# A change to a kernel

A Trainium2 kernel in Tile. Each change is traced through the code before it is run; then its result is given, and at the end why.

## The inputs

From the reference program:

~~~python
D_MODEL = 1024
BATCH = 1
SEQ = 256
DEPTH = 2
CONV_W = D_MODEL // 4
CONV_WIDTH = 31
DIFF_HEADS = 4
DIFF_HD = D_MODEL // 16
DIFF_VD = 2 * DIFF_HD
DN_HEADS = 4
DN_HD = D_MODEL // 16
DN_CONV = 5
DN_CHUNK = 64
Q_BLOCK = 128
ROPE_THETA = 10000.0
MIX_WIDTH = CONV_W + DIFF_HEADS * DIFF_VD + DN_HEADS * DN_HD
D_FF = 11 * D_MODEL // 4
N_EXPERTS = 8
TOP_K = 2
D_FF_EXPERT = 7 * D_MODEL // 2
N_DENSE = (DEPTH + 1) // 2
N_MOE = DEPTH // 2
DEEPNORM_ALPHA = (2 * DEPTH) ** 0.25
DEEPNORM_BETA = (8 * DEPTH) ** -0.25
LN_EPS = 1e-5
PROJ_SIZES = (2 * CONV_W,
              DIFF_HEADS * 2 * DIFF_HD,
              DIFF_HEADS * 2 * DIFF_HD,
              DIFF_HEADS * DIFF_VD,
              3 * DN_HEADS * DN_HD,
              DN_HEADS * DN_HD,
              2 * DN_HEADS,
              2 * DN_HEADS)
PROJ_DIM = sum(PROJ_SIZES)
DEPTH_2 = 1
GRID_W = 64
N_HEADS = 8
N_KV_HEADS = 2
HEAD_DIM = 64
GQA_GROUP = N_HEADS // N_KV_HEADS
LRU_BLOCKS = 8
LRU_C = 8.0
def setup_inputs(seed=0):
    out = dict(first_inputs(seed))
    for name, value in second_inputs(seed + 1).items():
        if name != "x":
            out[name + "_2"] = value
    return out
def setup_inputs(seed=0):
    import zlib
    import numpy as np
    out = dict(_drawn_inputs(seed))
    spreads = {}
    factors = {'conv_dw_b': 2.954,
     'conv_ln_g': 5.244,
     'conv_ln_b': 4.141,
     'diff_subln_g': 4.656,
     'dn_norm_g': 8.0,
     'norm1_g_2': 3.325,
     'q_norm_g_2': 25.804,
     'k_norm_g_2': 29.026,
     'ba_f_2': 64.0,
     'bx_f_2': 33.913,
     'ba_b_2': 64.0,
     'bx_b_2': 46.804,
     'norm2_g_2': 14.404,
     'up_conv_b_2': 29.499,
     'final_g_2': 7.941,
     'lru_conv_b_2': 7.78}
    for name, (base, spread) in spreads.items():
        noise = np.random.default_rng([zlib.crc32(name.encode()), seed]).standard_normal(out[name].shape)
        drawn = base * np.exp(spread * noise) if base else spread * noise
        out[name] = __import__('jax').numpy.asarray(drawn.astype(out[name].dtype))
    for name, factor in factors.items():
        out[name] = (out[name] * factor).astype(out[name].dtype)
    return out
~~~

## The kernel

This version passes the check below. Parts that the changes do not touch are left out, as marked.

~~~python
import math
from contextlib import ExitStack, nullcontext
import numpy as np
import concourse.bass as bass
import concourse.tile as tile
from concourse import mybir
from concourse._compat import with_exitstack
F32 = mybir.dt.float32
F32R = mybir.dt.float32r
I32 = mybir.dt.int32
AF = mybir.ActivationFunctionType
OP = mybir.AluOpType
AX = mybir.AxisListType
PSUM = bass.MemoryType.PSUM
S = 256
D = 1024
P = 128
# ... lines 18 to 28 left out
WIDE = 192
MORE = 3
KT = D // P
ALPHA = 4.0 ** 0.25
LN_EPS = 1e-5
UNIT = 4 * 272
CONST_COLS = {}
def constants():
# ... lines 37 to 39 left out
    same = half[:, None] == half[None, :]
    m = np.arange(64)
    out = []
    def put(name, a):
# ... lines 44 to 84 left out
class K:
    def __init__(self, tc, ctx, a):
        self.tc, self.ctx, self.a = tc, ctx, a
        self.nc = tc.nc
        self.V, self.A, self.G, self.T = self.nc.vector, self.nc.scalar, self.nc.gpsimd, self.nc.tensor
        self.const = self.pool("const", 1)
        self.wp = self.pool("wp", 1)
        self.xp = self.pool("xp", 1)
        self.ps = ctx.enter_context(tc.tile_pool(name="ps", bufs=1, space=PSUM))
        self.n = 0
        self.chunk = 0
        self.raws = [(self.wp, 3)]
# ... lines 97 to 104 left out
    def pool(self, name, bufs):
        return self.ctx.enter_context(self.tc.tile_pool(name=name, bufs=bufs))
# ... lines 107 to 111 left out
    def c(self, name, pat=None, **kw):
        o, n = CONST_COLS[name]
        a, b, t = [x for x in self.cst if x[0] <= o < x[1]][-1]
        ap = t[:, o - a:o - a + n]
        return ap.rearrange(pat, **kw) if pat else ap
    def bank(self, tag="mm", bufs=None):
        self.n += 1
        bufs = bufs or 4
        return self.ps.tile([P, 512], F32, tag=tag, name=f"{tag}{self.n}", bufs=bufs)
    def load(self, ap, n=4096):
        src = self.raws[self.chunk % len(self.raws)]
        self.chunk += 1
        raw = src[0].tile([P, 4096], F32, tag="raw", name=f"raw{self.chunk}", bufs=src[1]) if isinstance(src, tuple) else src
        self.nc.sync.dma_start(raw[:, :n], ap)
        return raw
    def split(self, src, shape, H=None, L=None, eng=None):
        self.n += 1
        hold = None
        if H is None:
            a, b = shape
            if self.hold:
                eng, hold = self.hold.pop(0)
            H = self.wp.tile([P, UNIT], F32R, tag="wH", name=f"wH{self.n}", bufs=4)[:, :a * b].rearrange(
                "p (a b) -> p a b", a=a)
            L = self.wp.tile([P, UNIT], F32R, tag="wL", name=f"wL{self.n}", bufs=4)[:, :a * b].rearrange(
                "p (a b) -> p a b", a=a)
        self.A.copy(H, src)
        with self.tc.issue_after(hold.ins) if hold else nullcontext():
            (eng or self.V).tensor_tensor(L, src, H.bitcast(F32), OP.subtract)
        return H, L
    def mm3(self, out, lh, ll, rh, rl, start, stop):
        self.T.matmul(out, lhsT=lh, rhs=rh, start=start, stop=False)
        self.T.matmul(out, lhsT=lh, rhs=rl, start=False, stop=False)
        return self.T.matmul(out, lhsT=ll, rhs=rh, start=False, stop=stop)
    def transpose(self, out, in_):
        n = in_.shape[0]
        self.tlast = self.T.transpose(out, in_, self.c("ident")[:n, :n])
    def rsqrt(self, out, src, scale, eps):
        self.V.tensor_scalar(out, src, scale, eps, op0=OP.mult, op1=OP.add)
        n = out.shape[1]
        return self.G.tensor_tensor(out, out, self.half_neg.to_broadcast([P, n]), OP.pow)
    def to_T(self, xn, HT, LT, width=D, t=None, tag="mm"):
# ... lines 154 to 157 left out
        else:
            for k in range(0, width // P, m):
# ... lines 160 to 165 left out
                last = self.V.tensor_tensor(LT[o], v, HT[o].bitcast(F32), OP.subtract)
# ... lines 167 to 170 left out
    def load_x(self, xT, xH, xL):
        for i in range(2):
            ks = slice(i * 4, i * 4 + 4)
# ... lines 174 to 180 left out
    def copy(self, name, out, in_):
        e = self.step(name)
        (e.copy if e is self.A else e.tensor_copy)(out, in_)
    def scale(self, name, out, in_, by):
        e = self.step(name)
        e.mul(out, in_, by) if e is self.A else e.tensor_scalar(out, in_, by, None, op0=OP.mult)
    def proj_T2(self, b, src, xH, xL, pat=None):
        for j in range(2):
            H, L = self.split(src[:, :, j * P:j * P + P], (KT, P), eng=self.unit_eng(pat))
            for k in range(KT):
                last = self.mm3(b[:, j * 256:j * 256 + 256], H[:, k], L[:, k], xH[:, k, :], xL[:, k, :], k == 0,
                                k == KT - 1)
        return last
    def proj_nat(self, outs, src, m, xH, xL, k0=0, first=0, last=KT - 1, pat=None):
        n, N = src.shape[1:]
        for j0 in range(0, n, m):
            H, L = self.split(src[:, j0:j0 + m], (m, N), eng=self.unit_eng(pat))
# ... lines 198 to 202 left out
    def layer_norm(self, r, t, g, b, add=None):
        V = self.V
# ... lines 205 to 227 left out
    def rms(self, xn, t, g, dst, add=None):
# ... lines 229 to 241 left out
    def warm(self, n, after=None):
        b = self.bank()
        z = self.zero[:, None, :].to_broadcast([P, 4, P])
        with self.tc.issue_after(after.ins) if after else nullcontext():
            for i in range(n):
                last = self.T.matmul(b.rearrange("p (a b) -> p a b", a=4), lhsT=self.zero, rhs=z, start=i == 0, stop=i == n - 1)
        return last
    def finish(self, xn, p, mm, HT, LT, after=None):
# ... lines 250 to 259 left out
        V = self.V
        ax, ex, z2 = (self.sm(list(x.shape), tag + c, 1) for c in "abc")
        V.scalar_tensor_tensor(ax, x, -1.0, x, op0=OP.mult, op1=OP.max)
        self.A.activation(ex, ax, AF.Exp, scale=-1.0)
        V.tensor_scalar(ax, ex, 2.0, None, op0=OP.add)
# ... lines 265 to 270 left out
        V.scalar_tensor_tensor(out, out, 1.0, ex, op0=OP.add, op1=OP.mult)
        V.tensor_scalar(ax, x, 0.0, None, op0=OP.max)
        V.scalar_tensor_tensor(out, out, 2.0, ax, op0=OP.mult, op1=OP.add)
    def sm(self, shape, tag, bufs=4):
        self.n += 1
        return self.mp.tile(shape, F32, tag="sm_" + tag, name=f"sm_{tag}{self.n}", bufs=bufs)
    def wk(self, cols, tag, bufs):
        self.n += 1
        return self.mp.tile([P, cols], F32, tag=tag, name=f"{tag}{self.n}", bufs=bufs)
    def mixer(self, layer, xn, xH, xL, after):
        V, A, G, T, a = self.V, self.A, self.G, self.T, self.a
# ... lines 282 to 284 left out
        def part(o, cols):
            r = self.load(w_in[P * o:P * (o + KT * cols)].rearrange("(p n) -> p n", p=P), KT * cols)
            return r[:, 0:KT * cols].rearrange("p (k f) -> p k f", k=KT)
# ... lines 288 to 324 left out
        held = None
# ... lines 326 to 335 left out
        acc = [[self.bank("acc") for n in range(2)] for t in range(2)]
# ... lines 337 to 342 left out
        after = after()
# ... lines 344 to 358 left out
    def gates(self, rows, shared):
        V, A, G, T = self.V, self.A, self.G, self.T
# ... lines 361 to 376 left out
        V.tensor_scalar(beta, beth, 1.0, 0.5, op0=OP.add, op1=OP.mult)
        V.tensor_scalar(beth, beta, 0.5, None, op0=OP.mult)
# ... lines 379 to 381 left out
        shared.update(beta=beta, beth=beth, g=g, mb=mb, E=E)
# ... lines 383 to 406 left out
    def deltanet(self, kz, qv, pp, rows, yH, yL, shared):
        V, A, G, T = self.V, self.A, self.G, self.T
# ... lines 409 to 447 left out
        def chunks(w, dst, m):
            bs = [self.bank("acc"), self.bank("acc")]
            for e in range(2):
                r = slice(e * 64, e * 64 + 64)
                for t in range(2):
                    for hp in range(2):
                        for h2 in range(2):
                            cs = slice(t * P + h2 * 64, t * P + h2 * 64 + 64)
                            o = (t * 2 + hp) * 64
                            T.matmul(bs[e][h2 * 64:h2 * 64 + 64, o:o + 64], lhsT=kT[r, hp, cs], rhs=w[r, hp, cs],
                                     start=True, stop=True)
            for e in range(2):
                ev = lambda ap: ap.rearrange("p (d r e m) -> p d r e m", d=2, e=2, m=64)[:, :, :, e]
                kv = bs[e][:, None, 0:256].rearrange("p o (r m) -> p o r m", m=64).to_broadcast([P, 2, 4, 64])
                V.tensor_tensor(ev(dst), kv, ev(m), OP.mult)
# ... lines 463 to 547 left out
        for r in range(8):
            for q in range(4):
                up = q % 2 == 0
                s = r if up else 8 + r
                src = qs[q + 1] if up else qs[q - 1]
# ... lines 553 to 592 left out
        V.tensor_scalar(eG8, eG, 0.125, None, op0=OP.mult)
# ... lines 594 to 618 left out
        for d in range(2):
# ... lines 620 to 623 left out
            for h2 in range(2):
                src = b[hv[h2]].rearrange("p (t n) -> p t n", t=2)
# ... lines 626 to 629 left out
        for h2 in range(2):
            hs = hv[h2]
# ... lines 632 to 644 left out
        for st in range(4):
# ... lines 646 to 659 left out
            if st < 3:
                Sn = self.wk(256, "S", 2).rearrange("p (d e n) -> p d e n", d=2, e=2)
                for d, (t, h2, hs) in enumerate(where):
                    if st:
                        V.tensor_tensor(Sn[:, d], St[:, d], dS[:, h2, d, t, :, None].to_broadcast([P, 2, 64]), OP.mult)
                    for h in range(4):
                        T.matmul(xb[h2][hv[h % 2], 128 + (h // 2) * 64:192 + (h // 2) * 64], lhsT=kd[hs, d * 8 + t * 4 + h],
                                 rhs=vnew[hs, h // 2, h % 2], start=True, stop=True)
# ... lines 668 to 672 left out
            for d, (t, h2, hs) in enumerate(where):
                for h in range(4):
                    e, c = h % 2, (t * 2 + h // 2) * 64
                    if st:
                        T.matmul(o[e][hs, c:c + 64], lhsT=qdT[hv[e], d, t, h // 2, hs], rhs=St[hv[e], d, h // 2],
                                 start=False, stop=st == 3 and e != h2 and h >= 2)
                    c += 256 * (e != h2)
                    T.matmul(o[h2][hs, c:c + 64], lhsT=QK[hs, d * 8 + t * 4 + h], rhs=vnew[hs, h // 2, e],
# ... lines 681 to 688 left out
        for h2 in range(2):
            self.copy("oc", o4[hv[h2], ::1 - 2 * h2], b4(h2, o[h2]))
# ... lines 691 to 705 left out
    def conv_branch(self, raw, xH, xL, pp, yH, yL, layer):
        V, A, G, T = self.V, self.A, self.G, self.T
        cb = []
        raw = raw()
        for u in range(2):
            b = self.bank()
            self.proj_T2(b, raw[:, :, u * 256:u * 256 + 256], xH, xL, pat=PATS[layer][4])
            cb.append(b.rearrange("p (j s) -> p j s", j=2))
# ... lines 714 to 721 left out
        A.activation(th, cb[1], AF.Tanh, scale=0.5)
# ... lines 723 to 725 left out
        acc = cv()
        yield
        prod = self.wk(1024, "t32", 1).rearrange("p (k s) -> p k s", k=4)
        for j in range(2):
            tw = w[:, j * 31:j * 31 + 31]
            A.activation(acc[:, j], cp[:, j, 15:271], AF.Identity, scale=tw[:, 15:16], bias=wb[:, j:j + 1])
# ... lines 732 to 735 left out
            else:
                for k0, n in ((0, 4), (4, 4), (8, 4), (12, 3), (16, 4), (20, 4), (24, 4), (28, 3)):
                    win = cp[:, j, k0:k0 + 256]
                    win = bass.AP(tensor=win.tensor, offset=win.offset, ap=[win.ap[0], [1, n], [1, 256]])
# ... lines 740 to 759 left out
        for t in range(2):
            ts = slice(t * P, (t + 1) * P)
# ... lines 762 to 765 left out
        for j in range(2):
            A.activation(th[:, j], acc[:, j], AF.Tanh, scale=hg[:, j:j + 1], bias=hg[:, 2 + j:3 + j])
            A.activation(u[:, j], acc[:, j], AF.Identity, scale=g[:, j:j + 1], bias=lb[:, j:j + 1])
        V.scalar_tensor_tensor(u, th, 1.0, u, op0=OP.add, op1=OP.mult)
# ... lines 770 to 773 left out
        self.split(v, None, yH[:, 0:2], yL[:, 0:2])
    def diff_attention(self, raws, xH, xL, rows, lambda_init, yH, yL, layer):
        V, A, G, T = self.V, self.A, self.G, self.T
# ... lines 777 to 782 left out
        V.reduce_sum(l2, pr, axis=AX.X)
# ... lines 784 to 787 left out
        for i in range(2):
            bs = [self.bank(), self.bank()]
            self.proj_nat(bs, raws(i), 2, xH, xL, pat=PATS[layer][1 + i])
            dst = self.wk(1024, "aT", 2).rearrange("p (h s) -> p h s", h=4)
            for t in range(2):
# ... lines 793 to 802 left out
                self.copy(f"rot{i}", dst[:, :, t * P:(t + 1) * P], b.rearrange("p (h s) -> p h s", h=4))
            qkT.append(dst)
# ... lines 805 to 807 left out
        self.proj_nat(bs, raws(2), 2, xH, xL, pat=PATS[layer][3])
        v = self.wk(1024, "av", 1).rearrange("p (t n) -> p t n", t=2)
        for t in range(2):
            self.copy("vv", v[:, t], bs[t])
        yield
        for t in range(2):
            for hp in range(2):
                if t + hp:
                    yield last
                hs = slice(2 * hp, 2 * hp + 2)
# ... lines 818 to 828 left out
                for h in range(2):
                    for m in range(2):
                        A.activation(pt[:, m, h], sh[m][:, h], AF.Exp, bias=mx[:, m, h:h + 1], scale=0.125,
# ... lines 832 to 841 left out
                self.copy("pT", pT, sh[0])
                for h in range(2):
                    for k in range(2):
                        last = T.matmul(ob[:, h * P:(h + 1) * P], lhsT=pT[:, h, k * P:(k + 1) * P],
# ... lines 846 to 852 left out
                for h in range(2):
                    ds = slice(h * P, (h + 1) * P)
                    V.scalar_tensor_tensor(yd[:, ds], ob[:, ds], rs[:, h:h + 1], gs, op0=OP.mult, op1=OP.mult)
                    self.transpose(sb[0][:, ds], yd[:, ds])
                o = (slice(None), slice(4 + 2 * hp, 6 + 2 * hp), slice(t * P, (t + 1) * P))
                self.split(sb[0][:, 0:256].rearrange("p (k s) -> p k s", k=2), None, yH[o], yL[o])
        yield last
    def ffn_wide(self, xH, xL, chunks, post, after):
        acc = [[self.bank("acc") for n in range(2)] for t in range(2)]
        total = sum(c[0] for c in chunks) // 2
        units, pend = [], []
        def down(items, after=None):
            HL = [(i, j, hH, hL, self.split(src[:, j:j + 1], (1, D))) for hH, hL, src, i in items for j in range(2)]
            for t in range(2):
                ts = slice(t * P, (t + 1) * P)
                for n in range(2):
                    for i, j, hH, hL, (H, L) in HL:
                        ns = slice(n * 512, n * 512 + 512)
                        mm = self.mm3(acc[t][n], hH[:, j, ts], hL[:, j, ts], H[:, 0, ns], L[:, 0, ns],
                                 i == 0 and j == 0, i == total - 1 and j == 1)
                if after:
                    after(t, acc[t], mm)
        f0 = 0
        for nf, pa, pb, pd in chunks:
            cols = nf * P
            ra, rb, rd = (self.load(p, KT * cols) for p in (pa, pb, pd))
            ra, rb = (r[:, :KT * cols].rearrange("p (k f) -> p k f", k=KT) for r in (ra, rb))
            rd = rd[:, :KT * cols].rearrange("p (f d) -> p f d", d=D)
            for u in range(nf // 2):
                banks = []
                for r in (ra, rb):
                    b = self.bank()
                    self.proj_T2(b, r[:, :, u * 256:u * 256 + 256], xH, xL)
                    banks.append(b)
                h = post(banks[0], banks[1], f0 + 2 * u)
                self.n += 1
                hH = self.mp.tile([P, 2, S], F32R, tag="hH", name=f"hH{self.n}", bufs=2)
                hL = self.mp.tile([P, 2, S], F32R, tag="hL", name=f"hL{self.n}", bufs=2)
                self.split(h, None, hH, hL)
                units.append((hH, hL, rd[:, 2 * u:2 * u + 2], len(units)))
                if 1 < len(units) < total:
                    down(units[-2:-1])
            f0 += nf
        down(units[-2:], after)
    def swiglu(self, ba, bb, f):
        s = self.wk(512, "ff", 3)
        self.A.activation(s, ba, AF.Silu)
        self.V.tensor_tensor(s, s, bb, OP.mult)
        return s.rearrange("p (j s) -> p j s", j=2)
    def logits(self, t, xH, xL):
# ... lines 903 to 905 left out
        ts = slice(t * P, (t + 1) * P)
        for k in range(KT):
            self.T.matmul(bv, lhsT=xH[:, k, ts], rhs=self.rr[:, k], start=k == 0, stop=False)
            last = self.T.matmul(bv, lhsT=xL[:, k, ts], rhs=self.rr[:, k], start=False, stop=k == KT - 1)
        if t == 1 and WARM[2]:
            self.warm(WARM[2], last)
    def route(self):
        V, A, G, T, a = self.V, self.A, self.G, self.T, self.a
# ... lines 914 to 920 left out
        self.consts(self.mp, CONST_COLS["split2"], CONSTS.shape[1])
# ... lines 922 to 928 left out
        A.copy(lg, bv[:, :, 0:8])
# ... lines 930 to 933 left out
        def pick(dst, src, mx):
            V.reduce_max(mx, src, axis=AX.X)
            V.tensor_tensor(eq, src, bc(mx), OP.is_equal)
# ... lines 937 to 940 left out
            V.scalar_tensor_tensor(dst, dst, 0.0, eq, op0=OP.is_equal, op1=OP.mult)
# ... lines 942 to 947 left out
        V.tensor_scalar(g1, e2, 1.0, None, op0=OP.add)
        V.reciprocal(g1, g1)
        V.tensor_tensor(e2, e2, g1, OP.mult)
        V.tensor_tensor(comb, sel1, bc(g1), OP.mult)
        V.tensor_tensor(l2, sel, bc(e2), OP.mult)
        V.tensor_tensor(comb, comb, l2, OP.add)
        V.tensor_tensor(sel, sel, sel1, OP.add)
        V.tensor_copy(zs[:, 1], sel[:, 0])
        V.tensor_tensor(zs[:, 2], sel[:, 0], sel[:, 1], OP.add)
        b = self.bank()
        T.matmul(b[:, 0:24], lhsT=self.c("before"), rhs=selz, start=True, stop=False)
        T.matmul(b[:, 0:24], lhsT=self.c("ones"), rhs=zs, start=False, stop=True)
        place = s8("place")
        V.scalar_tensor_tensor(place, b[:, 0:16].rearrange("p (t e) -> p t e", t=2), 1.0, sel, op0=OP.add, op1=OP.mult)
        V.tensor_scalar(place, place, -1.0, None, op0=OP.add)
        cnt = take([P, 8])
        V.tensor_copy(cnt, b[:, 16:24])
        c7 = cnt[:, 1:8]
        ahead, tie = take([P, 7, 7]), take([P, 7, 7])
        ca, cb = c7[:, None, :].to_broadcast([P, 7, 7]), c7[:, :, None].to_broadcast([P, 7, 7])
        V.tensor_tensor(ahead, ca, cb, OP.is_gt)
        V.tensor_tensor(tie, ca, cb, OP.is_equal)
        V.tensor_tensor(tie, tie, self.c("low8", "p (e f) -> p e f", e=8)[:, 0:7, 0:7], OP.mult)
        V.tensor_tensor(ahead, ahead, tie, OP.add)
        rank = take([P, 7])
        V.reduce_sum(rank, ahead, axis=AX.X)
        io = self.c("iota")
        R = ahead
        V.tensor_tensor(R, rank[:, None, :].to_broadcast([P, 7, 7]), io[:, 0:7, None].to_broadcast([P, 7, 7]), OP.is_equal)
        def by_rank(dst, src, n):
            for i in range(n):
                V.tensor_tensor(tie, R, src(i)[:, None, :].to_broadcast([P, 7, 7]), OP.mult)
                V.reduce_sum(dst(i), tie, axis=AX.X)
        ids, ns = take([P, 7]), take([P, 7])
        by_rank(lambda i: ids, lambda i: io[:, 1:8], 1)
        idi = self.xp.tile([P, 8], I32, name="idi")
        V.tensor_copy(idi[:, 0:7], ids)
        pl, cm = self.xp.tile([P, 2, 8], F32, name="pl"), s8("cm")
        V.tensor_copy(pl[:, :, 0:1], place[:, :, 0:1])
        V.tensor_copy(cm[:, :, 0:1], comb[:, :, 0:1])
        by_rank(lambda i: pl[:, i, 1:8], lambda i: place[:, i, 1:8], 2)
        by_rank(lambda i: cm[:, i, 1:8], lambda i: comb[:, i, 1:8], 2)
# ... lines 990 to 1037 stand in the diff
                self.transpose(b[:, t * P:(t + 1) * P], oh[:, t, sl].bitcast(F32))
            for t in range(2):
                T.matmul(b[:, 256:258], lhsT=oh[:, t, sl], rhs=cmp_[:, t, r], start=t == 0, stop=t == 1)
            o = self.mp.tile([P, S], F32R, tag="ohT", name=f"ohT{self.n}", bufs=2)
            V.tensor_copy(o, b[:, 0:S])
            ohT.append(o)
            gc = self.sm([P, 2], "gc")
            V.tensor_copy(gc, b[:, 256:258])
            V.tensor_tensor(gc[:, 0:1], gc[:, 0:1], gc[:, 1:2], OP.add)
            gcs.append(gc)
        yield
        for i, (gc, acc) in enumerate(zip(gcs, accs())):
            h = tile(D, "rscr" if i else "yH")
            h = [h[:, ns] for ns in half]
            l = [self.wk(512, "ff", 3).bitcast(F32R) for n in half] if i else [tile(D, "yL")]
            l = l if i else [l[0][:, ns] for ns in half]
            for n in range(2):
                A.activation(h[n], acc[n], AF.Copy, scale=gc[:, 0:1])
                V.scalar_tensor_tensor(l[n], acc[n], gc[:, 0:1], h[n].bitcast(F32), op0=OP.mult, op1=OP.subtract)
            ys.append((h, l))
        yield
        for t in range(2):
            for n in range(2):
                b = self.bank()
                for i in range(len(slots)):
                    for j, y in enumerate(ys[i]):
# ... lines 1064 to 1153 stand in the diff
        self.raws, self.chunk = [(self.wp, 3)] * 3 + [(self.mp, MORE)] * MORE, 0
        xnH = self.mp.tile([P, 2, D], F32R, tag="xnH", name="xnH")
        xnL = self.mp.tile([P, 2, D], F32R, tag="xnL", name="xnL")
        with self.tc.issue_after(self.last.ins):
# ... lines 1158 to 1184 stand in the diff
        mm = self.warm(WARM[3]) if WARM[3] else None
        for t in range(2):
            self.layer_norm(xn, t, g, b)
        for t in range(2):
            p, *_ = self.rms(xn, t, g2, h)
        xH, xL = self.xT_tiles("b2")
        self.finish(h, p, mm, xH, xL)
        return xH, xL, ahead
    def block2_loads(self, n0, n1):
        parts = {"l": [(0, 512)], "q": [(512, 512), (1024, 256)], "y": [(1280, 512)]}
        order = sorted(parts, key=ORDER2.index)
        raws = []
        for g in order:
            for o, n in parts[g]:
                if n0 <= len(raws) < n1:
                    r = self.load(self.a["w_in2"][P * KT * o:P * KT * (o + n)].rearrange("(p n) -> p n", p=P), KT * n)
                    raws.append((g, r[:, 0:KT * n].rearrange("p (k f) -> p k f", k=KT)))
                else:
                    raws.append((g, None))
        return [r for r in raws if r[1] is not None]
    def block2_in(self, xn, xH, xL, ahead):
        V, A, G, T, a = self.V, self.A, self.G, self.T, self.a
        lp = self.mp.tile([P, 44], F32, tag="lp", name="lp")
        A.dma_start(lp, a["lru_p"])
        gr = self.mp.tile([P, 128], F32, tag="gr", name="gr")
        A.dma_start(gr, a["qk_g"].partition_broadcast(P))
        self.consts(self.mp, CONST_COLS["split"], CONST_COLS["split2"])
        lw = self.mp.tile([P, 16, P], F32, tag="lw", name="lw")
        A.dma_start(lw, a["lru_w"])
        yH, yL = self.xT_tiles("b2y")
        left = self.block2_loads(3, 4)
        raws = lambda g: [r for n, r in ahead + left if n == g]
        gy = self.wk(1024, "gy", 1).rearrange("p (j s) -> p j s", j=4)
        gens = {
            "y": self.lru_gate(raws("y")[0], xH, xL, gy),
            "l": self.lru(raws("l")[0], xH, xL, yH, yL, lp, lw, gy),
            "q": self.gqa(*raws("q"), xH, xL, yH, yL, gr),
        }
        for g in ORDER2:
            next(gens[g], None)
        for g in gens:
            assert next(gens[g], 0) == 0, g
        acc = [[self.bank("acc") for n in range(2)] for t in range(2)]
        wos = [self.load(a["w_out2"][n])[:, :4096].rearrange("p (k f) -> p k f", k=KT) for n in range(2)]
# ... lines 1229 to 1231 left out
        HL = [(n, k, self.split(wos[n][:, k:k + 2], (2, 512))) for n in range(2) for k in (0, 2)]
        h = self.wk(2048, "h2", 1).rearrange("p (t d) -> p t d", t=2)
        g, rms = self.row(a["rows2"][1]), []
        for t in range(2):
            ts = slice(t * P, (t + 1) * P)
            for n, k, (H, L) in HL:
                for j in range(2):
                    mm = self.mm3(acc[t][n], yH[:, k + j, ts], yL[:, k + j, ts], H[:, j], L[:, j], False, k + j == 3)
            rms.append(self.rms(xn, t, g, h, lambda n, r: V.tensor_tensor(r, r, acc[t][n], OP.add)))
            p = next(rms[t])
        for r in rms:
            list(r)
        self.finish(h, p, mm, yH, yL)
        return h, yH, yL
    def block2(self, xn, xH, xL, ahead):
        V, A, G, T, a = self.V, self.A, self.G, self.T, self.a
        h, xH, xL = self.block2_in(xn, xH, xL, ahead)
        up = self.mp.tile([P, 48 * 4], F32, tag="upp", name="upp")
        A.dma_start(up, a["up_p"])
        cw = up[:, 0:144].rearrange("p (f k) -> p f k", k=3)
        def post(bg, bv, f):
            outs = []
            for b, f0 in ((bg, f), (bv, f + 24)):
                s = self.wk(1024, "l4", 8)[:, 0:512]
                for j in range(2):
                    d, sr, fj = s[:, j * 256:j * 256 + 256], b[:, j * 256:j * 256 + 256], f0 + j
                    A.activation(d, sr, AF.Identity, scale=cw[:, fj, 1:2], bias=up[:, 144 + fj:145 + fj])
                    V.scalar_tensor_tensor(d[:, 1:], sr[:, :-1], cw[:, fj, 0:1], d[:, 1:], op0=OP.mult, op1=OP.add)
                    V.scalar_tensor_tensor(d[:, :-1], sr[:, 1:], cw[:, fj, 2:3], d[:, :-1], op0=OP.mult, op1=OP.add)
                outs.append(s)
# ... lines 1262 to 1266 left out
        def after(t, acc, mm):
            rms.append(self.rms(xn, t, g, h, lambda n, r: V.tensor_tensor(r, r, acc[n], OP.add)))
            next(rms[t])
# ... lines 1270 to 1280 left out
    def lru(self, rx, xH, xL, yH, yL, lp, lw, gy):
        V, A, G, T, a = self.V, self.A, self.G, self.T, self.a
        cw, cb, gb, lam = lp[:, 0:16], lp[:, 16:20], lp[:, 20:36], lp[:, 36:44]
        t4 = lambda tag="l4", bufs=8: self.wk(1024, tag, bufs).rearrange("p (j s) -> p j s", j=4)
        xc = t4("xc", 1)
        for u in range(2):
            b = self.bank("acc")
            self.proj_T2(b, rx[:, :, u * 256:u * 256 + 256], xH, xL, pat=PATS2[1])
            for j in range(2):
                jj, src = 2 * u + j, b[:, j * 256:j * 256 + 256]
                d = xc[:, jj]
                w = lambda i: cw[:, jj * 4 + i:jj * 4 + i + 1]
                A.activation(d, src, AF.Identity, scale=w(2), bias=cb[:, jj:jj + 1])
                for i in (0, 1, 3):
                    off = i - 2
                    lo, hi = max(0, -off), S - max(0, off)
                    V.scalar_tensor_tensor(d[:, lo:hi], src[:, lo + off:hi + off], w(i), d[:, lo:hi], op0=OP.mult, op1=OP.add)
# ... lines 1298 to 1301 left out
        V.tensor_scalar(gh, gb, 0.5, None, op0=OP.mult)
# ... lines 1303 to 1307 left out
        for d in range(2):
            for g in range(2):
                for u in range(2):
                    b = self.bank("acc")
                    for j in range(2):
                        i = (d * 2 + g) * 4 + 2 * u + j
                        T.matmul(b[:, j * 256:j * 256 + 256], lhsT=lw[:, i], rhs=xc[:, 2 * u + j], start=True, stop=True)
                        A.activation(ri[d][g][:, 2 * u + j], b[:, j * 256:j * 256 + 256], AF.Tanh, bias=gh[:, i:i + 1], scale=0.5)
            for j in range(4):
                s = sc[:, 0, d * 4 + j:d * 4 + j + 1]
                A.activation(ths[d][:, j], ri[d][0][:, j], AF.Tanh, scale=s, bias=s)
            for j in range(4):
                ae, s = ri[d][0][:, j], sc[:, 1, d * 4 + j:d * 4 + j + 1]
                A.activation(ae, ae, AF.Exp, scale=s, bias=s)
# ... lines 1322 to 1324 left out
        hs = []
        for d in range(2):
# ... lines 1327 to 1330 left out
            st = 0 if d == 0 else S - 1
# ... lines 1332 to 1334 left out
            for j in range(4):
                rv = slice(None) if d == 0 else slice(None, None, -1)
                V.tensor_tensor_scan(th[:, j, rv], ae[:, j, rv], sq[:, j, rv], 0.0, OP.mult, OP.add)
            hs.append(th)
            yield
        V.tensor_tensor(hs[0], hs[0], hs[1], OP.add)
        V.scalar_tensor_tensor(hs[0], hs[0], 0.5, gy, op0=OP.mult, op1=OP.mult)
        self.split(hs[0], None, yH[:, 4:8], yL[:, 4:8])
    def gqa(self, rq, rkv, xH, xL, yH, yL, gr):
        V, A, G, T, a = self.V, self.A, self.G, self.T, self.a
        tabs = []
        for i in range(2):
# ... lines 1347 to 1353 left out
            tabs.append((cg, sg))
        def normed(b, t, n, tab):
# ... lines 1356 to 1366 left out
            for x in range(2):
                xs = slice(x * 32, x * 32 + 32)
# ... lines 1369 to 1380 left out
        for t in range(2):
# ... lines 1382 to 1385 left out
            A.copy(qT[:, :, t * P:(t + 1) * P], b.rearrange("p (j s) -> p j s", j=4))
# ... lines 1387 to 1389 left out
        for t in range(2):
            A.copy(v[:, t], bs[t][:, 128:256])
# ... lines 1392 to 1394 left out
            A.copy(kT[:, t * P:(t + 1) * P], b[:, 0:P])
        for t in range(2):
            for jp in range(2):
# ... lines 1398 to 1410 left out
                for e in range(2):
                    for i in range(2):
                        A.activation(pt[:, e, i], s4[e][:, i], AF.Exp, bias=mx[:, e, i:i + 1], scale=0.125,
                                     accum_out=sm[:, e, i:i + 1])
                for e in range(2):
                    for i in range(2):
                        for k in range(2):
                            ks = slice(k * P, k * P + P)
                            self.transpose(s4[e][:, i, ks], pt[:, e, i, ks])
                    (V.tensor_copy, A.copy)[e](pT[:, e], s4[e])
# ... lines 1421 to 1433 left out
                o = (slice(None), slice(jp, 4, 2), slice(t * P, (t + 1) * P))
                self.split(yt, None, yH[o], yL[o])
@with_exitstack
def forward(ctx, tc, a):
# ... lines 1438 to 1440 left out
    xn = k.xp.tile([P, 2, D], F32, name="xn")
    lnr = a["ln"]
    for layer in range(2):
        with tc.tile_pool(name=f"mix{layer}", bufs=1, reuse_waits="tile") as k.mp:
            xH, xL = k.mixer(layer, xn, xH, xL, lambda: k.after_mixer(layer, xn))
        with tc.tile_pool(name=f"ffn{layer}", bufs=1, reuse_waits="tile") as k.mp:
            if layer == 0:
                f, chunks, o = a["ffn"], [], 0
                for nf in (4, 4, 4, 4, 4, 2):
                    n = P * nf * D
                    chunks.append([nf] + [f[o + j * n:o + j * n + n].rearrange("(p n) -> p n", p=P) for j in range(3)])
# ... lines 1452 to 1454 left out
                def after(t, acc, mm):
                    p = k.add_norm(xn, t, acc, g, b)
                    if t == 1:
                        k.finish(xn, p, mm, nH, nL)
                k.ffn_wide(xH, xL, chunks, k.swiglu, after)
                xH, xL = nH, nL
            else:
                xH, xL, ahead = k.moe(xn)
    with tc.tile_pool(name="b2", bufs=1, reuse_waits="tile") as k.mp:
        k.block2(xn, xH, xL, ahead)
def tiles(w, cols, groups=None):
    k, n = w.shape
    w = w.reshape(k // P, P, n).transpose(1, 0, 2)
    return [np.ascontiguousarray(w[:, :, o:o + m]).reshape(-1) for o, m in cols]
# ... lines 1469 to 1471 left out
def pack(i):
    f = {k: np.asarray(v) for k, v in i.items()}
    out = {"cst": CONSTS}
    x = f["x"][0]
    out["xT"] = np.ascontiguousarray(x.T.reshape(KT, P, S).transpose(1, 0, 2))
    out["xn"] = np.ascontiguousarray(x.reshape(2, P, D).transpose(1, 0, 2))
    w_in, mp, mr, wo = [], [], [], []
    for l in range(2):
        w = f["w_in"][l]
        c, q, k, v, dn, z, ba = (slice(a, b) for a, b in
# ... lines 1482 to 1484 left out
        w_in.append(np.concatenate(tiles(w2, [(512, 256), (0, 512), (768, 272)] + [(1040 + 512 * j, 512) for j in range(4)])))
        mp.append(np.concatenate([a.reshape(P, -1) for a in (
            chan(f["conv_dw"][l]), chan(f["conv_dw_b"][l]), chan(f["conv_ln_g"][l]), chan(f["conv_ln_b"][l]),
            chan(f["dn_conv"][l]), f["conv_pw"][l].reshape(2, P, 256).transpose(1, 0, 2))], 1))
        mr.append(np.concatenate([f["dn_norm_g"][l], f["dn_a_log"][l].ravel(), f["dn_dt_bias"][l].ravel(),
# ... lines 1490 to 1492 left out
        wo.append(np.stack([t.reshape(P, 4096) for t in tiles(o, [(0, 512), (512, 512)])]))
    out["w_in"], out["mix_p"], out["mix_r"], out["w_o"] = (np.ascontiguousarray(np.stack(a)) for a in (w_in, mp, mr, wo))
    out["ln"] = np.ascontiguousarray(np.stack([f["ln1_g"], f["ln1_b"], f["ln2_g"], f["ln2_b"]], 1))
    def gated(wa, wb, wd, nfs):
        parts, o = [], 0
        for nf in nfs:
            n = nf * P
            parts += tiles(wa[:, o:o + n], [(0, n)]) + tiles(wb[:, o:o + n], [(0, n)])
            parts.append(np.ascontiguousarray(wd[o:o + n].reshape(nf, P, D).transpose(1, 0, 2)).reshape(-1))
            o += n
        return np.concatenate(parts)
    out["ffn"] = gated(f["ffn_w1"][0], f["ffn_w3"][0], f["ffn_w2"][0], (4, 4, 4, 4, 4, 2))
    out["router"] = np.ascontiguousarray(f["router_w"][0].reshape(KT, P, 8).transpose(1, 0, 2))
# ... lines 1506 to 1508 left out
    q = w[:, 0:512].reshape(D, 8, 64)[:, [0, 4, 1, 5, 2, 6, 3, 7]].reshape(D, 512)
# ... lines 1510 to 1543 left out
~~~

## The check

Each version is built for the chip and then run in the instruction-level simulator with its race detector on. The run must end, and the outputs must be finite and agree with the reference within bounds. A version can fail by a data race, a semaphore race, a deadlock, NaN or inf, wrong values, a read of memory that it has not written, or a refusal by the build. The simulator fills memory that was never written with NaN and refuses most reads of bytes that still belong to an earlier tile. Tile gives a tile its slot at its first write; tiles of one tag take their slots in the order in which the code first writes them, while other ready work may be reordered; a deadlock over slots is found when the kernel is built.

## Change 1, to the kernel above

~~~diff
--- before.py
+++ after.py
@@ -990,48 +990,51 @@
         by_rank(lambda i: ns, lambda i: c7, 1)
         V.tensor_tensor(ns[:, 1:2], ns[:, 1:2], cnt[:, 0:1], OP.max)
         V.scalar_tensor_tensor(ns[:, 1:2], ns[:, 0:1], P - WIDE, ns[:, 1:2], op0=OP.add, op1=OP.max)
+        V.scalar_tensor_tensor(ns[:, 1:2], ns[:, 3:4], 64.0, ns[:, 1:2], op0=OP.add, op1=OP.max)
         V.tensor_copy(idi[:, 7:8], ns[:, 1:2])
         cmp_ = self.xp.tile([P, 2, 8, 2], F32R, name="combp")
         A.copy(cmp_[:, :, :, 0], cm)
         V.tensor_tensor(cmp_[:, :, :, 1], cm, cmp_[:, :, :, 0].bitcast(F32), OP.subtract)
         return pl, cmp_, idi
-    def gather(self, xnH, xnL, pl, cols, wide=False, into=None):
+    def gather(self, xnH, xnL, pl, parts, into=None):
         V, A, T = self.V, self.A, self.T
-        w = [P, WIDE - P, WIDE - P] if wide else [S // len(cols)] * len(cols)
         if into is None:
             self.n += 1
             into = [self.mp.tile([P, 2, S], F32R, tag="oh", name=f"oh{self.n}", bufs=2), *self.xT_tiles(f"g{self.n}")]
         oh, gH, gL = into
         for t in range(2):
-            for i, (r, slot0) in enumerate(cols):
-                last = V.tensor_scalar(oh[:, t, sum(w[:i]):sum(w[:i + 1])], self.c("iota")[:, 0:w[i]], float(slot0),
-                                       pl[:, t, r:r + 1], op0=OP.add, op1=OP.is_equal)
-        if not wide and cols[0] == (0, 0):
+            for over, r, slot0 in parts:
+                for o in ((P, P + 64) if over else (0,)):
+                    last = V.tensor_scalar(oh[:, t, o:o + (64 if over else P)], self.c("iota")[:, 0:64 if over else P],
+                                           float(slot0), pl[:, t, r:r + 1], op0=OP.add, op1=OP.is_equal)
+        if parts[0] == (False, 0, 0):
             self.hold = [(self.V, last)] * HOLD0
-        for k in range(0, KT, 2):
+        c0 = P if parts[0][0] else 0
+        w = P * (not parts[0][0]) + 64 * parts[-1][0]
+        m = 4 if w <= P else 2
+        for k in range(0, KT, m):
+            ks = slice(k, k + m)
             for src, low in ((xnH, False), (xnL, True)):
                 b = self.bank()
-                for kk in range(2):
+                v = b.rearrange("p (k s) -> p k s", k=m)[:, :, 0:w]
+                for kk in range(m):
                     for t in range(2):
-                        T.matmul(b[:, kk * 256:kk * 256 + 256], lhsT=src[:, t, (k + kk) * P:(k + kk + 1) * P], rhs=oh[:, t],
+                        T.matmul(v[:, kk], lhsT=src[:, t, (k + kk) * P:(k + kk + 1) * P], rhs=oh[:, t, c0:c0 + w],
                                  start=t == 0, stop=t == 1)
-                v = b.rearrange("p (k s) -> p k s", k=2)
-                ks = slice(k, k + 2)
                 if not low:
-                    n = WIDE if wide else S
-                    A.copy(gH[:, ks, 0:n], v[:, :, 0:n])
-                elif wide:
-                    V.tensor_copy(gL[:, ks, 0:P], v[:, :, 0:P])
-                    V.tensor_copy(gH[:, ks, WIDE:S], v[:, :, WIDE:S])
+                    A.copy(gH[:, ks, c0:c0 + w], v)
                 else:
-                    V.tensor_copy(gL[:, ks], v)
-        return oh, gH, gL
-    def scatter(self, oh, cmp_, r, slots, accs, xacc, scale=1.0):
+                    if c0 == 0:
+                        V.tensor_copy(gL[:, ks, 0:P], v[:, :, 0:P])
+                    if c0 + w > P:
+                        V.tensor_copy(gH[:, ks, P + 64:S], v[:, :, w - 64:w])
+        return into
+    def scatter(self, oh, cmp_, slots, accs, xacc, scale=1.0):
         V, A, T = self.V, self.A, self.T
         tile = lambda n, tag: self.mp.tile([P, n], F32R, tag=tag, name=f"{tag}{self.n}", bufs=1)
         half = [slice(n * 512, n * 512 + 512) for n in range(2)]
         ohT, gcs, ys = [], [], []
-        for sl in slots:
+        for r, sl in slots:
             self.n += 1
             b = self.bank()
             for t in range(2):
@@ -1064,90 +1067,127 @@
                         T.matmul(b, lhsT=ohT[i][:, t * P:(t + 1) * P], rhs=y[n], start=i == 0 and j == 0,
                                  stop=i == len(slots) - 1 and j == 1)
                 V.scalar_tensor_tensor(xacc[:, t, half[n]], xacc[:, t, half[n]], scale, b, op0=OP.mult, op1=OP.add)
-    def experts(self, jobs, cmp_, xacc):
+    def experts(self, groups, xnH, xnL, pl, cmp_, xacc, between=None):
         V, A, T = self.V, self.A, self.T
-        over = slice(P, 2 * P)
-        pend = None
+        main, over = slice(0, P), slice(P, 2 * P)
+        state = {}
         def mm2(out, lh, rh, rl, start, stop):
             T.matmul(out, lhsT=lh, rhs=rh, start=start, stop=False)
             T.matmul(out, lhsT=lh, rhs=rl, start=False, stop=stop)
-        def down(job, c, hH, hL, hO, rd):
-            wide = job[4]
+        def down(job, c, hs, rd):
+            rd = rd.rearrange("p (f d) -> p f d", d=D)
             if c == 0:
-                self.acc = [[self.bank("acc") for n in range(2)] for i in range(1 + wide)]
-            rd = rd.rearrange("p (f d) -> p f d", d=D)
+                for o in hs:
+                    state["acc"][o] = [self.bank("acc") for n in range(2)]
             for j in range(4):
                 H, L = self.split(rd[:, j:j + 1], (1, D))
                 for n in range(2):
                     ns = slice(n * 512, n * 512 + 512)
                     ends = (c == 0 and j == 0, c == 6 and j == 3)
-                    self.mm3(self.acc[0][n], hH[:, j], hL[:, j], H[:, 0, ns], L[:, 0, ns], *ends)
-                    if wide:
-                        mm2(self.acc[1][n], hO[:, j], H[:, 0, ns], L[:, 0, ns], *ends)
-        def scatter(job, oh):
-            return self.scatter(oh, cmp_, job[0], [job[3], over] if job[4] else [job[3]], lambda: self.acc, xacc, job[5])
-        got, rest = jobs[0][2](), None
-        for i, job in enumerate(jobs):
-            r, w, gather, sl, wide, scale = job
-            if gather:
-                oh, gH, gL = got
-            for c in range(7):
-                raws = [self.load(w(c, j)) for j in range(2)]
-                rd = pend and self.load(pend[0][1](pend[1], 2))
-                put = pend and pend[1] == 6 and scatter(pend[0], pend[3])
-                if put:
+                    for o, h in hs.items():
+                        acc = state["acc"][o][n]
+                        if o:
+                            mm2(acc, h[:, j], H[:, 0, ns], L[:, 0, ns], *ends)
+                        else:
+                            self.mm3(acc, h[0][:, j], h[1][:, j], H[:, 0, ns], L[:, 0, ns], *ends)
+        steps = [(g, j, c) for g in groups for j, c in g[2]]
+        first = {id(g): (g[2][0], g[2][-1]) for g in groups}
+        pend, rest, into = None, None, None
+        def gather(g, only=None):
+            nonlocal into
+            parts = sorted(p for w, ps in g[0] for p in ps) if only is None else only
+            into = self.gather(xnH, xnL, pl, parts, into if only and only[0][0] else None)
+        late = None
+        for n, (g, j, c) in enumerate(steps):
+            w, parts = g[0][j]
+            if between and g is groups[1]:
+                between()
+                between = None
+            if (j, c) == first[id(g)][0]:
+                if len(g) > 3:
+                    gather(g, g[3])
+                    late = [p for p in sorted(p for w_, ps in g[0] for p in ps) if p not in g[3]]
+                elif n == 0:
+                    gather(g)
+                oh, gH, gL = into
+            if late and late[0] in parts:
+                gather(g, late)
+                late = None
+            raws = [self.load(w(c, i)) for i in range(2)]
+            put = None
+            if pend:
+                (g0, j0, c0), hs = pend
+                rd = self.load(g0[0][j0][0](c0, 2))
+                if (j0, c0) == first[id(g0)][1]:
+                    slots = [(r, over if o else main) for o, r, s in sorted(p for w_, ps in g0[0] for p in ps)]
+                    put = self.scatter(state["oh"], cmp_, slots, lambda: [state["acc"][o] for o in sorted(state["acc"])],
+                                       xacc, g0[1])
                     next(put)
-                banks, others = [], []
-                for j in range(2):
+            banks, others = [], []
+            kinds = [o for o, r, s in parts]
+            for i in range(2):
+                if False in kinds:
                     banks.append(self.bank())
-                    if wide:
-                        others.append(self.bank())
-                    x = raws[j].rearrange("p (k f) -> p k f", k=KT)
-                    for k in range(KT):
-                        if k % 2 == 0:
-                            H, L = self.split(x[:, k:k + 2], (2, 512))
-                        self.mm3(banks[j], gH[:, k, sl], gL[:, k, sl], H[:, k % 2], L[:, k % 2], k == 0, k == KT - 1)
-                        if wide:
-                            mm2(others[j], gH[:, k, over], H[:, k % 2], L[:, k % 2], k == 0, k == KT - 1)
-                    if j == 0 and rest:
-                        list(rest)
-                        rest = None
+                if True in kinds:
+                    others.append(self.bank())
+                x = raws[i].rearrange("p (k f) -> p k f", k=KT)
+                for k in range(KT):
+                    if k % 2 == 0:
+                        H, L = self.split(x[:, k:k + 2], (2, 512))
+                    ends = (k == 0, k == KT - 1)
+                    if banks:
+                        self.mm3(banks[i], gH[:, k, main], gL[:, k, main], H[:, k % 2], L[:, k % 2], *ends)
+                    if others:
+                        mm2(others[i], gH[:, k, over], H[:, k % 2], L[:, k % 2], *ends)
+                if i == 0 and rest:
+                    list(rest)
+                    rest = None
+            if banks:
                 s = self.wk(512, "ff", 3)
                 A.activation(s, banks[0], AF.Silu)
                 V.tensor_tensor(s, s, banks[1], OP.mult)
-                if wide:
-                    so = [self.wk(512, "ff", 3) for j in range(2)]
-                    A.copy(so[0], others[0])
-                    V.tensor_copy(so[1], others[1])
-                if c == 6 and i + 1 < len(jobs) and jobs[i + 1][2]:
-                    got = jobs[i + 1][2]()
-                if pend:
-                    down(pend[0], pend[1], *pend[2], rd)
-                if put:
-                    next(put)
-                    rest = put
+            if others:
+                so = [self.wk(512, "ff", 3) for i in range(2)]
+                A.copy(so[0], others[0])
+                V.tensor_copy(so[1], others[1])
+            if n + 1 < len(steps) and steps[n + 1][0] is not g and len(steps[n + 1][0]) < 4:
+                gather(steps[n + 1][0])
+            if pend:
+                down(j0, c0, hs, rd)
+            hs = {}
+            self.n += 1
+            if banks:
                 b = self.bank()
-                for j in range(4):
-                    self.transpose(b[:, j * P:(j + 1) * P], s[:, j * P:(j + 1) * P])
-                self.n += 1
+                for i in range(4):
+                    self.transpose(b[:, i * P:(i + 1) * P], s[:, i * P:(i + 1) * P])
                 hH = self.mp.tile([P, 4, P], F32R, tag="hH", name=f"hH{self.n}", bufs=1)
                 hL = self.mp.tile([P, 4, P], F32R, tag="hL", name=f"hL{self.n}", bufs=1)
-                hO = None
                 self.split(b.rearrange("p (f s) -> p f s", f=4), None, hH, hL)
-                if wide:
-                    b = self.bank()
-                    for j in range(2):
-                        for f in range(4):
-                            T.matmul(b[:, j * 256 + f * 64:j * 256 + f * 64 + 64], lhsT=so[j][:, f * P:(f + 1) * P],
-                                     rhs=self.c("fold"), start=True, stop=True)
-                    s = self.wk(512, "ff", 3)[:, 0:256]
-                    A.activation(s, b[:, 0:256], AF.Silu)
-                    V.tensor_tensor(s, s, b[:, 256:512], OP.mult)
-                    hO = self.mp.tile([P, 4, P], F32R, tag="hO", name=f"hO{self.n}", bufs=1)
-                    self.split(s.rearrange("p (f s) -> p f s", f=4), None, hO[:, :, 0:64], hO[:, :, 64:P])
-                pend = (job, c, (hH, hL, hO), oh)
-        down(pend[0], pend[1], *pend[2], self.load(w(6, 2)))
-        list(scatter(pend[0], pend[3]))
+                hs[False] = (hH, hL)
+            if others:
+                b = self.bank()
+                for i in range(2):
+                    for f in range(4):
+                        T.matmul(b[:, i * 256 + f * 64:i * 256 + f * 64 + 64], lhsT=so[i][:, f * P:(f + 1) * P],
+                                 rhs=self.c("fold"), start=True, stop=True)
+                s = self.wk(512, "ff", 3)[:, 0:256]
+                A.activation(s, b[:, 0:256], AF.Silu)
+                V.tensor_tensor(s, s, b[:, 256:512], OP.mult)
+                hO = self.mp.tile([P, 4, P], F32R, tag="hO", name=f"hO{self.n}", bufs=1)
+                self.split(s.rearrange("p (f s) -> p f s", f=4), None, hO[:, :, 0:64], hO[:, :, 64:P])
+                hs[True] = hO
+            if put:
+                next(put)
+                rest = put
+            if (j, c) == first[id(g)][0]:
+                state.update(acc={}, oh=oh)
+            pend = ((g, j, c), hs)
+        (g0, j0, c0), hs = pend
+        rd = self.load(g0[0][j0][0](c0, 2))
+        slots = [(r, over if o else main) for o, r, s in sorted(p for w_, ps in g0[0] for p in ps)]
+        put = self.scatter(state["oh"], cmp_, slots, lambda: [state["acc"][o] for o in sorted(state["acc"])], xacc, g0[1])
+        down(j0, c0, hs, rd)
+        list(put)
     def moe(self, xn):
         V, A, nc, a = self.V, self.A, self.nc, self.a
         w = a["moe"]
@@ -1158,27 +1198,33 @@
             for t in range(2):
                 self.split(xn[:, t], None, xnH[:, t], xnL[:, t], eng=self.G)
         pl, cmp_, idi = self.route()
-        regs = [None] + [nc.sync.value_load(idi[0:1, r:r + 1], min_val=0, max_val=7) for r in range(7)]
+        regs = {}
         def part(r):
             if r == 0:
                 return lambda c, j: w[0, c, j]
-            return lambda c, j: w[bass.ds(regs[r], 1), c, j].rearrange("o p n -> (o p) n")
-        halves = [slice(0, P), slice(P, 2 * P)]
-        def gather(*cols, wide=False):
-            return lambda: self.gather(xnH, xnL, pl, cols, wide)
-        most = nc.values_load(idi[0:1, 7:8], min_val=0, max_val=S)
-        jobs = [(0, part(0), gather((0, 0), (0, P)), halves[0], False, ALPHA),
-                (1, part(1), gather((1, 0), (1, P), (1, P), wide=True), halves[0], True, 1.0)]
-        jobs += [(r, part(r), None if r % 2 else gather((r, 0), (r + 1, 0)), halves[r % 2], False, 1.0) for r in range(2, 8)]
-        self.experts(jobs, cmp_, xn)
+            def ap(c, j):
+                if r not in regs:
+                    regs[r] = nc.sync.value_load(idi[0:1, r - 1:r], min_val=0, max_val=7)
+                return w[bass.ds(regs[r], 1), c, j].rearrange("o p n -> (o p) n")
+            return ap
+        def pair(n, o, scale, order=None, now=None):
+            order = order or [(j, c) for c in range(7) for j in range(2)]
+            g = ([(part(n[0]), [(False, *n)]), (part(o[0]), [(True, *o)])], scale, order)
+            return g if now is None else (*g, now)
+        most = []
+        chunks = lambda j: [(j, c) for c in range(7)]
+        lead = [(0, 0), (0, 1)] + [x for c in range(5) for x in ((1, c), (0, c + 2))] + [(1, 5), (1, 6)]
+        self.experts([pair((0, 0), (4, 0), ALPHA, lead, [(False, 0, 0)]), pair((2, 0), (5, 0), 1.0),
+                      ([(part(1), [(False, 1, 0), (True, 1, P)])], 1.0, chunks(0)),
+                      pair((3, 0), (6, 0), 1.0), ([(part(7), [(True, 7, 0)])], 1.0, chunks(0))], xnH, xnL, pl, cmp_, xn,
+                     lambda: most.append(nc.values_load(idi[0:1, 7:8], min_val=0, max_val=S)))
         self.raws = [(self.wp, 3)]
         ahead = self.block2_loads(0, 3)
         g = self.row(a["ln"][1, 2], "rscr")
         self.raws = [(self.mp, MORE)]
-        with self.tc.If(most > P):
-            rest = [[(0, P), (2, P)], [(3, P), (1, WIDE)]]
-            self.experts([(cols[i][0], part(cols[i][0]), None if i else gather(*cols), halves[i], False, 1.0)
-                          for cols in rest for i in range(2)], cmp_, xn)
+        with self.tc.If(most[0] > P):
+            self.experts([pair((0, P), (4, 64), 1.0), pair((2, P), (5, 64), 1.0), pair((3, P), (6, 64), 1.0),
+                          pair((1, WIDE), (7, 64), 1.0)], xnH, xnL, pl, cmp_, xn)
         self.raws = [(self.wp, 3)]
         b, g2 = self.row(a["ln"][1, 3], "yL"), self.row(a["rows2"][0], "yH")
         h = self.mp.tile([P, 2, D], F32, tag="xnH", name="h1", bufs=1)
~~~

### Trace

1. Hunks in order.
 - (a) `route`: one more `V.scalar_tensor_tensor` on `ns[:, 1:2]`, reading `ns[:, 3:4]`; `idi[:, 7:8]` is fed by it.
 - (b) `gather`: takes `parts` of `(over, r, slot0)`, and can fill an existing `into`; touches tag `oh` (bufs 2), the `xT_tiles`, "mm" banks and `self.hold`.
 - (c) `scatter`: `slots` is now a list of `(r, sl)`; tags `ohT`, `gc`, `yH`, `yL`, `rscr`, `ff`.
 - (d) `experts`: rewritten over groups and steps; tags `ff`, `hH`, `hL`, `hO`, "acc" and "mm" banks, `raw`.
 - (e) `moe`: lazy sync registers, a late `values_load`, pairs in the main pass, and pairs inside the `If`.

2. Hunk (a). `ns` holds counts by rank: column 0 is r = 1, column 3 is r = 4. The line gives max(count(r4) + 64, old), and > 128 means count(r4) > 64, the width of an overflow part. Only column 1 was overwritten earlier, so column 3 is intact. Tokens number 256 with two picks each, 512 in all, so r4 ≤ 128 and count(r4) + 64 is ≤ 192, under `max_val=S`. This closes.

3. Hunk (b), three forms.
 - Main only: `c0 = 0`, `w = 128`, `m = 4`. Each bank holds 4 × 128 columns, all written; `gL[:, ks, 0:P]` is filled, and `c0 + w > P` is false.
 - Both: `w = 192`, `m = 2`. `gH[0:192]` is written from the high source, and the low source goes to `gL[0:128]` and `gH[192:256]`.
 - Overflow only: `c0 = 128`, `w = 64`, `m = 4`, `v` is `[:, :, 0:64]`; it writes `gH[128:192]` and then `gH[192:256]`.
 - `oh` columns 128..191 and 192..255 get the same one-hot, so the overflow scatter sums the two halves. Columns read by the gather end at 192 at most, all written in the same call.
 - Several `start` groups share a bank, but each finishes (t = 0, 1) before the next starts. The Trainium skill's PSUM page says that `first_mm` clears bits and not data, so earlier columns survive.

4. Hunk (d), group 0. `lead` is (0,0), (0,1), (1,0), (0,2), (1,1), ..., (0,6), (1,5), (1,6).
 - Step 0 calls `gather(g, [(False, 0, 0)])` with new tiles; `late = [(True, 4, 0)]`.
 - Step 2, (1,0): `late[0] in parts` holds, so the overflow columns of the same `into` are filled before `others` reads `gH[:, k, over]`.
 - Step 0 ends with `state.update(acc={}, oh=oh)`. Step 1's `down` with c = 0 makes `acc[False]`; step 3's makes `acc[True]`. That is four "acc" banks in all.
 - Chunk order per job is 0..6, so the `ends` flags are right.

5. Group change, steps 13 to 15. Step 13 gathers group 1 after its own matmuls; `oh` has two slots, so the old one-hot remains. In step 14 `put` is built with the old `state["oh"]`; `down` of (1,6) closes the old banks; the second `next(put)` evaluates `accs()` before `state.update`. Step 15 runs `list(rest)` and only then `down` makes new banks. Does `state` change too early? No: `if put: next(put)` precedes the update.

6. `ff`, three slots. In a step with both kinds, `s`, `so[0]`, `so[1]` fill them; the fold `s` follows the transposes of the first `s`; the two `l` tiles of `scatter` follow the fold matmuls that end `so`. The next step's `s` comes after `list(rest)` has read `l`. `hH`, `hL`, `hO` (bufs 1) are rewritten after `down` has read the old ones. This closes.

7. Registers. `ap` fills `regs[r]` on first use. The main pass uses 4, 2, 5, 1, 3, 6, 7, so every register is loaded before the `If`. `between` runs at group 1, so `most[0]` exists before `self.tc.If(most[0] > P)`.

8. Hunk (c) with hunk (e): which slots does `scatter` take inside the `If`? The code is:
 `h = tile(D, "rscr" if i else "yH")`, with `tile` giving `bufs=1` from `self.mp`.
 With one slot only i = 0 runs, and "rscr" is untouched. Before the change, every job inside the `If` had `job[4]` False, so `slots` was `[job[3]]` and only "yH" and "yL" were used there.
 After the change each job list inside the `If` is a `pair`, for example `pair((0, P), (4, 64), 1.0)`. Then `slots = [(0, main), (4, over)]`, two accumulators exist, and i = 1 runs: `A.activation(h[n], ...)` first-writes a new "rscr" tile.

9. Is another "rscr" tile live at that point? Before the `If` stands `g = self.row(a["ln"][1, 2], "rscr")`, unchanged. Its reader comes after the `If`: `self.layer_norm(xn, t, g, b)`. The body of `row` is left out, so that its second argument is the tag in `self.mp` is read from use: `b` and `g2` are put on "yL" and "yH" only after the `If`, exactly the two of scatter's `tile` tags that the old `If` body used, while `g` sat on the one of them it did not use. The row is D floats, the width of the scatter tile.

10. Consequence. "rscr" has one slot. `row` gives it to `g` at the load. The first `scatter` in the `If` needs it for i = 1. The release of `g` depends on all its accessors, the layer norm among them, which follows the `If` and needs the `If` body's `xn`. The body is scheduled as a unit that the later layer norm cannot enter. So the write of `h` waits for the layer norm, and the layer norm waits for the body: a cycle. It does not depend on whether `most` exceeds 128, since the body is scheduled either way.

11. Could the main pass meet this first? Its "rscr" tiles (groups 0 to 3) end in `list(rest)` before the next is written, and `g` comes after `self.experts` has returned, so there is no cycle there.

12. Remaining places. `raw` in the `If`: `(self.mp, MORE)` has 3 slots for two inputs and one `rd`, each read before its slot recurs; `ahead` keeps the three `wp` slots. Coverage in the `If`: r0, r2 and r3 take 128..255, r1 takes 192..319, r4..r7 take 64..127. The arithmetic is right, so values are not the fault.

13. Weighing. The arithmetic, the order of the state and the banks close. The one fault is the single "rscr" slot held by `g` across an `If` whose body now writes that tag. It is met when slots are assigned, before any value is computed, on every schedule. The remaining doubt is the unseen body of `row`. The forecast is a deadlock over slots, found at the build.

Verdict before the run: it deadlocks (chance of passing: 14 in 100).

### Result

The version deadlocked.

~~~text
DeadlockException: Deadlock detected!
Tile rscr2144_16306 (needed by I-14214, BassTileConditionalBlock from kernel.py::1225) is waiting for a slot of tag 'rscr' of pool 'ffn1' (bufs=1); all of that tag's slots are held by row1836_14212.
Tile raw340_22157 (needed by I-22158, InstDMACopy from kernel.py::125) is waiting for a slot of tag 'raw' of pool 'wp' (bufs=3); all of that tag's slots are held by raw169_14206, raw170_14208, raw171_14210.
If the tiles on a line above must be live at the same time, raise bufs= for their tag or give some of them another tag.
  line 1586, in kernel: with tile.TileContext(nc) as tc:
~~~

## Trying a fix

Steps 8 to 10 found it: row1836_14212 is g on "rscr", and rscr2144_16306 is the i = 1 scatter tile needed by block I-14214. The second line, raw340_22157 behind raw169, raw170 and raw171, likely shows block 2's load waiting for ahead's blocked readers.

~~~diff
--- before.py
+++ after.py
@@ -1221,5 +1221,4 @@
         self.raws = [(self.wp, 3)]
         ahead = self.block2_loads(0, 3)
-        g = self.row(a["ln"][1, 2], "rscr")
         self.raws = [(self.mp, MORE)]
         with self.tc.If(most[0] > P):
@@ -1227,4 +1226,5 @@
                           pair((1, WIDE), (7, 64), 1.0)], xnH, xnL, pl, cmp_, xn)
         self.raws = [(self.wp, 3)]
+        g = self.row(a["ln"][1, 2], "rscr")
         b, g2 = self.row(a["ln"][1, 3], "yL"), self.row(a["rows2"][0], "yH")
         h = self.mp.tile([P, 2, D], F32, tag="xnH", name="h1", bufs=1)
~~~

With g loaded after the If, the body's "rscr" tiles wait only for earlier scatters, and g waits for the body's last one, as b and g2 do on their tags. No tag, slot or space is added, and layer_norm still reads g later. The remaining risk is a second fault in the rewritten experts, such as a race or a wrong value, that the failed build had hidden. Chance of passing: 84 in 100.

The patched version passed the check.

The run confirms that the move lets the build order every tile and that the outputs pass, though the patched version was not run on a chip. The pairs in the `If` stay as the change wrote them, so the fault is cured. What is given up is loading `g` ahead of the block. The result does not show whether `most[0]` exceeded 128, so the values that the pairs inside the `If` give are not proven.

## Why change 1 failed

The deciding rule is that a one-slot tag cannot serve both a tile first written before an `If` and last read after it by work that needs the block's result, and another tile first written inside it, because Tile schedules the block as one unit. It comes from the message and the code's order. Before the change each job in the `If` gave `scatter` one slot, so that body never reached i = 1.

On a chip. The build stops while the instructions are being ordered, so no program exists and nothing reaches a chip.

The trace in hindsight. The forecast was right, and by the real cause. Steps 8 to 10 decided it, and they hold. Step 9 rested on the left-out body of `row`, inferred from its uses; the holder that the message names settles that doubt. Step 11's claim that the main pass does not meet the cycle first fits the message, which names the conditional block. The patched version passed with all four pairs still in the `If`, so the fault was the order of the load and the block together with the pairing, not the pairing alone. Step 2's bound and step 12's coverage rest on their arithmetic; no run tested either alone.

To carry over. When a change makes code inside a Tile `If` write one more tag, check whether a tile of that tag loaded before the block has its last reader after it, and count the tag's slots.
